# Sliding-window attention: transposed probabilities and values regrouped into plain 128-key tiles with a 16-key remainder, one PSUM bank per head

A Trainium2 kernel in raw Bass, reviewed for correctness before it was run.

## The reference

~~~python
import math
import jax, jax.numpy as jnp
from jax import lax
import numpy as np
D_MODEL = 2048
BATCH = 1
SEQ = 256
DEPTH = 2
N_MIXERS = 2
N_META = 16
BLOCK = 128
WINDOW = 128
A_HEAD_DIM = 64
A_Q_HEADS = D_MODEL // A_HEAD_DIM
A_KV_HEADS = A_Q_HEADS // 8
A_GROUP = A_Q_HEADS // A_KV_HEADS
A_WIDTH = A_Q_HEADS * A_HEAD_DIM
A_KV_WIDTH = A_KV_HEADS * A_HEAD_DIM
A_IN = 2 * A_WIDTH + 2 * A_KV_WIDTH
B_HEAD_DIM = 128
B_HEADS = D_MODEL // B_HEAD_DIM
B_WIDTH = B_HEADS * B_HEAD_DIM
B_IN = 4 * B_WIDTH
B_PAD = BLOCK - N_META
N_BUCKETS = 32
MAX_DISTANCE = 128
N_A_LAYERS = (DEPTH + 1) // 2
N_B_LAYERS = DEPTH // 2
DEEPNORM_ALPHA = (2.0 * DEPTH) ** 0.25
DEEPNORM_BETA = (8.0 * DEPTH) ** -0.25
LN_EPS = 1e-5
NEG = -1e30
kernel_name = "hybrid_swa_sink_stickbreak_deepnorm"
def layer_norm(x, g, b):
    xf = x.astype(jnp.float32)
    mu = jnp.mean(xf, axis=-1, keepdims=True)
    var = jnp.mean(jnp.square(xf - mu), axis=-1, keepdims=True)
    y = (xf - mu) * lax.rsqrt(var + LN_EPS) * g.astype(jnp.float32) + b.astype(jnp.float32)
    return y.astype(x.dtype)
def t5_bucket(dist):
    max_exact = N_BUCKETS // 2
    d = jnp.maximum(dist, 0)
    df = jnp.maximum(d, 1).astype(jnp.float32)
    large = max_exact + (jnp.log(df / max_exact) / math.log(MAX_DISTANCE / max_exact)
                         * (N_BUCKETS - max_exact)).astype(jnp.int32)
    large = jnp.minimum(large, N_BUCKETS - 1)
    return jnp.where(d < max_exact, d, large)
def head_bias(rel_bias, dist):
    return rel_bias[t5_bucket(dist)].astype(jnp.float32)
def sliding_window_sink_attention(q, k, v, sinks, rel_bias):
    f32 = jnp.float32
    b, L = q.shape[0], q.shape[1]
    n_blk = (L - N_META) // BLOCK
    q = q.reshape(b, L, A_KV_HEADS, A_GROUP, A_HEAD_DIM).astype(f32) * (A_HEAD_DIM ** -0.5)
    k = k.reshape(b, L, A_KV_HEADS, A_HEAD_DIM).astype(f32)
    v = v.reshape(b, L, A_KV_HEADS, A_HEAD_DIM).astype(f32)
    qm, km, vm = q[:, :N_META], k[:, :N_META], v[:, :N_META]
    qb = q[:, N_META:].reshape(b, n_blk, BLOCK, A_KV_HEADS, A_GROUP, A_HEAD_DIM)
    kb = k[:, N_META:].reshape(b, n_blk, BLOCK, A_KV_HEADS, A_HEAD_DIM)
    vb = v[:, N_META:].reshape(b, n_blk, BLOCK, A_KV_HEADS, A_HEAD_DIM)
    pad = ((0, 0), (1, 0), (0, 0), (0, 0), (0, 0))
    kl = jnp.concatenate([jnp.pad(kb, pad)[:, :-1], kb], axis=2)
    vl = jnp.concatenate([jnp.pad(vb, pad)[:, :-1], vb], axis=2)
    i = jnp.arange(BLOCK)
    c = jnp.arange(2 * BLOCK)
    d_loc = i[:, None] + BLOCK - c[None, :]
    ok_loc = (d_loc >= 0) & (d_loc < WINDOW)
    no_prev = (jnp.arange(n_blk)[:, None, None] == 0) & (c[None, None, :] < BLOCK)
    ok_loc = ok_loc[None] & ~no_prev
    bias_loc = jnp.moveaxis(head_bias(rel_bias, d_loc), -1, 0).reshape(
        A_KV_HEADS, A_GROUP, BLOCK, 2 * BLOCK)
    s_loc = jnp.einsum('bnqhgd,bnshd->bnhgqs', qb, kl) + bias_loc
    s_loc = jnp.where(ok_loc[:, None, None], s_loc, NEG)
    qpos = N_META + jnp.arange(n_blk)[:, None] * BLOCK + i[None, :]
    d_meta = qpos[..., None] - jnp.arange(N_META)
    bias_meta = head_bias(rel_bias, d_meta).reshape(
        n_blk, BLOCK, N_META, A_KV_HEADS, A_GROUP).transpose(0, 3, 4, 1, 2)
    s_meta = jnp.einsum('bnqhgd,bshd->bnhgqs', qb, km) + bias_meta
    sink_logit = sinks.astype(f32).reshape(A_KV_HEADS, A_GROUP, 1, 1)
    sink = jnp.broadcast_to(sink_logit, s_meta.shape[:-1] + (1,))
    p = jax.nn.softmax(jnp.concatenate([s_meta, s_loc, sink], axis=-1), axis=-1)
    o = (jnp.einsum('bnhgqs,bshd->bnqhgd', p[..., :N_META], vm)
         + jnp.einsum('bnhgqs,bnshd->bnqhgd', p[..., N_META:N_META + 2 * BLOCK], vl))
    o = o.reshape(b, n_blk * BLOCK, A_WIDTH)
    d_mm = jnp.arange(N_META)[:, None] - jnp.arange(N_META)[None, :]
    bias_mm = jnp.moveaxis(head_bias(rel_bias, d_mm), -1, 0).reshape(
        A_KV_HEADS, A_GROUP, N_META, N_META)
    s_mm = jnp.einsum('bqhgd,bshd->bhgqs', qm, km) + bias_mm
    s_mm = jnp.where(d_mm >= 0, s_mm, NEG)
    sink_m = jnp.broadcast_to(sink_logit, s_mm.shape[:-1] + (1,))
    p_mm = jax.nn.softmax(jnp.concatenate([s_mm, sink_m], axis=-1), axis=-1)
    o_m = jnp.einsum('bhgqs,bshd->bqhgd', p_mm[..., :N_META], vm).reshape(b, N_META, A_WIDTH)
    return jnp.concatenate([o_m, o], axis=1)
def stick_breaking_attention(q, k, v):
    f32 = jnp.float32
    b, L = q.shape[0], q.shape[1]
    n_blk = (L - N_META) // BLOCK
    q = q.reshape(b, L, B_HEADS, B_HEAD_DIM).astype(f32) * (B_HEAD_DIM ** -0.5)
    k = k.reshape(b, L, B_HEADS, B_HEAD_DIM).astype(f32)
    v = v.reshape(b, L, B_HEADS, B_HEAD_DIM).astype(f32)
    kpad = ((0, 0), (B_PAD, 0), (0, 0), (0, 0))
    kp = jnp.pad(k, kpad)
    vp = jnp.pad(v, kpad)
    kpos = jnp.arange((n_blk + 1) * BLOCK) - B_PAD
    upper = (jnp.arange(BLOCK)[:, None] >= jnp.arange(BLOCK)[None, :]).astype(f32)
    def block_out(qblk, qpos, n_kb):
        nq = qblk.shape[1]
        kk = kp[:, :n_kb * BLOCK]
        vv = vp[:, :n_kb * BLOCK]
        pos = kpos[:n_kb * BLOCK]
        z = jnp.einsum('bqhd,bshd->bhqs', qblk, kk)
        visible = (pos[None, :] >= 0) & (pos[None, :] < qpos[:, None])
        sp = jnp.where(visible, jax.nn.softplus(z), 0.0).reshape(b, B_HEADS, nq, n_kb, BLOCK)
        tw = jnp.einsum('bhqks,sj->bhqkj', sp, upper, precision=lax.Precision.HIGHEST)
        tot = tw[..., 0]
        later = lax.cumsum(tot, axis=3, reverse=True) - tot
        tail = (tw + later[..., None]).reshape(b, B_HEADS, nq, n_kb * BLOCK)
        w = jnp.exp(jnp.where(visible, z - tail, -jnp.inf))
        return jnp.einsum('bhqs,bshd->bqhd', w, vv)
    outs = [block_out(q[:, :N_META], jnp.arange(N_META), 1)]
    for n in range(n_blk):
        start = N_META + n * BLOCK
        qpos = start + jnp.arange(BLOCK)
        outs.append(block_out(q[:, start:start + BLOCK], qpos, n + 2))
    return jnp.concatenate(outs, axis=1).reshape(b, L, B_WIDTH)
def branch_a(h, w_in, sinks, w_out, rel_bias):
    z = h @ w_in
    q, k, v, gate = jnp.split(
        z, [A_WIDTH, A_WIDTH + A_KV_WIDTH, A_WIDTH + 2 * A_KV_WIDTH], axis=-1)
    o = sliding_window_sink_attention(q, k, v, sinks, rel_bias).astype(h.dtype)
    return (o * jax.nn.silu(gate)) @ w_out
def branch_b(h, w_in, w_out):
    z = h @ w_in
    q, k, v, gate = jnp.split(z, [B_WIDTH, 2 * B_WIDTH, 3 * B_WIDTH], axis=-1)
    o = stick_breaking_attention(q, k, v).astype(h.dtype)
    return (o * jax.nn.silu(gate)) @ w_out
def setup_inputs(seed: int = 0) -> dict:
    key = jax.random.key(seed)
    ks = jax.random.split(key, 10)
    f32 = jnp.float32
    nrm = jax.random.normal
    x = nrm(ks[0], (BATCH, SEQ, D_MODEL), f32)
    meta_tokens = nrm(ks[1], (N_META, D_MODEL), f32)
    rel_bias = 0.5 * nrm(ks[2], (N_BUCKETS, A_Q_HEADS), f32)
    w_in_a = nrm(ks[3], (N_A_LAYERS, D_MODEL, A_IN), f32) * D_MODEL ** -0.5
    sinks_a = 0.5 * nrm(ks[4], (N_A_LAYERS, A_Q_HEADS), f32)
    w_out_a = nrm(ks[5], (N_A_LAYERS, A_WIDTH, D_MODEL), f32) * (A_WIDTH ** -0.5 * DEEPNORM_BETA)
    w_in_b = nrm(ks[6], (N_B_LAYERS, D_MODEL, B_IN), f32) * D_MODEL ** -0.5
    w_out_b = nrm(ks[7], (N_B_LAYERS, B_WIDTH, D_MODEL), f32) * (B_WIDTH ** -0.5 * DEEPNORM_BETA)
    ln_g = 1.0 + 0.02 * nrm(ks[8], (DEPTH, D_MODEL), f32)
    ln_b = 0.02 * nrm(ks[9], (DEPTH, D_MODEL), f32)
    return {"x": x, "meta_tokens": meta_tokens, "rel_bias": rel_bias,
            "w_in_a": w_in_a, "sinks_a": sinks_a, "w_out_a": w_out_a,
            "w_in_b": w_in_b, "w_out_b": w_out_b, "ln_g": ln_g, "ln_b": ln_b}
def reference(x, meta_tokens, rel_bias, w_in_a, sinks_a, w_out_a, w_in_b, w_out_b, ln_g, ln_b):
    b = x.shape[0]
    meta = jnp.broadcast_to(meta_tokens.astype(x.dtype)[None], (b, N_META, D_MODEL))
    h = jnp.concatenate([meta, x], axis=1)
    for i in range(DEPTH):
        j = i // N_MIXERS
        if i % N_MIXERS == 0:
            y = branch_a(h, w_in_a[j], sinks_a[j], w_out_a[j], rel_bias)
        else:
            y = branch_b(h, w_in_b[j], w_out_b[j])
        h = layer_norm(DEEPNORM_ALPHA * h + y, ln_g[i], ln_b[i])
    return h[:, N_META:]
_drawn_inputs = setup_inputs
def setup_inputs(seed=0):
    import zlib
    import numpy as np
    out = dict(_drawn_inputs(seed))
    spreads = {}
    factors = {'rel_bias': 3.276, 'sinks_a': 35.307}
    for name, (base, spread) in spreads.items():
        noise = np.random.default_rng([zlib.crc32(name.encode()), seed]).standard_normal(out[name].shape)
        drawn = base * np.exp(spread * noise) if base else spread * noise
        out[name] = __import__('jax').numpy.asarray(drawn.astype(out[name].dtype))
    for name, factor in factors.items():
        out[name] = (out[name] * factor).astype(out[name].dtype)
    return out
~~~

## The kernel before

This version passed the check below.

Parts that the change does not touch are left out, as marked.

~~~python
import numpy as np
import concourse.bass as bass
from concourse import mybir
from contextlib import ExitStack
D = 2048
META = 16
SEQ = 256
T = META + SEQ
BLK = 128
KT = D // 128
HALF = KT // 2
CW = 256
ALPHA = (2.0 * 2) ** 0.25
EPS = 1e-5
NEG = -1e30
A_HD = 64
A_SCALE = A_HD ** -0.5
B_SCALE = 128 ** -0.5
N_BUCKETS = 32
LOC = 384
TAB = LOC + T
SW = 272 + 144 + 16
B_K1, B_K2, B_Z = 256, 400, 416
B_Q1, B_Q2 = BLK - META, SEQ - META
P_K, P_V, P_Q0 = 0, 1, 2
A_ITERS = 8
P_OUT_A = P_Q0 + 2 * A_ITERS
P_B = P_OUT_A + D // CW
B_ITERS = 8
P_OUT_B = P_B + 4 * B_ITERS
N_PAIRS = P_OUT_B + D // CW
N_CHUNKS = 2 * N_PAIRS
RAW_SLOTS = 2
SPLIT_SLOTS = 4
WORK = 2 * 2 * D
def trunk(nc, xT, chunks, rel_bias, sinks, onehot, tab_mask, consts, ln_cols, ln_rows, table, out):
    f32, f32r = mybir.dt.float32, mybir.dt.float32r
    ALU, ACT, AX = mybir.AluOpType, mybir.ActivationFunctionType, mybir.AxisListType
    with ExitStack() as ctx:
        def sb(name, shape, dt=f32):
            return ctx.enter_context(nc.sbuf_tensor(name, shape, dt))
        def sem(name):
            return ctx.enter_context(nc.semaphore(name))
# ... lines 44 to 67 left out
        work = sb("work", [128, WORK])
        def carve(sizes):
            at, views = 0, {}
            for name, shape in sizes:
                n = int(np.prod(shape))
                v = work[:, at:at + n]
                if len(shape) == 2:
                    v = v.rearrange("p (a b) -> p a b", b=shape[1])
                if len(shape) == 3:
                    v = v.rearrange("p (a b c) -> p a b c", b=shape[1], c=shape[2])
                views[name] = v
                at += n
            assert at <= WORK, (at, WORK)
            return views
        a = carve([("q", (2, T)), ("gate", (2, T)), ("og", (T,)), ("kT", (2, T)), ("V", (2, 256)), ("VM", (256,)),
                   ("V_cur", (2, 128)), ("VM_cur", (128,)), ("bias", (4, SW)), ("t", (4, SW)),
                   ("ptx", (2, 400)), ("pty", (512,)), ("neg_sink", (A_ITERS * 12,))])
        neg_sink = a["neg_sink"]
        setup = carve([("skip", (4000,)), ("onehot", (TAB,)), ("mask", (TAB,)), ("rel", (N_BUCKETS,)),
                       ("consts", (6, 128)), ("tab", (TAB,)), ("sink", (A_ITERS * 12,))])
        ln = carve([("skip", (3400,)), ("shift", (T,)), ("pair", (T,)), ("c_sum", (T,)), ("sq_sum", (T,)),
                    ("sq", (2, T)), ("mu", (T,)), ("mu2", (T,)), ("rstd", (T,)), ("var", (T,))])
        b = carve([("q", (2, SEQ)), ("kT", (2, T)), ("vT", (2, T)), ("V", (2, 384)),
                   ("w", (2, B_Z)), ("sp", (2, B_Z)), ("gate", (2, SEQ)), ("og", (SEQ,))])
        f = carve([("r", (2, D)), ("gb", (2, D))])
        bank = [ctx.enter_context(nc.psum_tensor(f"bank{n}", [128, 512], f32)) for n in range(8)]
        acc = bank[0:2]
        scores = bank[2:4]
        ptx_bank, pty_bank, o_a = bank[4:6], bank[6], bank[7]
        z_bank, o_b = bank[2:4], bank[5:7]
        last_acc = (bank[2:4], bank[4:6])
        k_acc_0 = bank[5:7]
        raw_loaded = [sem(f"raw_loaded{s}") for s in range(RAW_SLOTS)]
        hi_ready, lo_ready, half_used = sem("hi_ready"), sem("lo_ready"), sem("half_used")
        tile_full = [sem("tile_full0"), sem("tile_full1")]
        tile_free = [sem("tile_free0"), sem("tile_free1")]
        x_loaded = [sem(f"x_loaded{n}") for n in range(5)]
        first_loaded = [sem(f"first_loaded{n}") for n in range(6)]
# ... lines 106 to 121 left out
        ln_step, normed, h_offset = sem("ln_step"), sem("normed"), sem("h_offset")
        prepared_rows, mu_copied, rows_centred = sem("prepared_rows"), sem("mu_copied"), sem("rows_centred")
        z_ready, sp_abs, sp_exp, sp_ln = sem("z_ready"), sem("sp_abs"), sem("sp_exp"), sem("sp_ln")
        sp_ready, sp_hi_ready, sp_lo_ready = sem("sp_ready"), sem("sp_hi_ready"), sem("sp_lo_ready")
        tail_ready, vtb_ready, vb_copied = sem("tail_ready"), sem("vtb_ready"), sem("vb_copied")
        gateb_exp, gateb_den, rs_guess = sem("gateb_exp"), sem("gateb_den"), sem("rs_guess")
        ht_ready, r_ready, rows_loaded = sem("ht_ready"), sem("r_ready"), sem("rows_loaded")
        summed, fin_step, out_ready, stored = sem("summed"), sem("fin_step"), sem("out_ready"), sem("stored")
        centred, last_full, last_rows = sem("centred"), sem("last_full"), sem("last_rows")
        PT_A, PV_A, O_A = 2 * 3 * A_ITERS, 4 * A_ITERS, 2 * A_ITERS
        block = ctx.enter_context(nc.Block())
        X_PARTS = ((0, 2), (2, 4), (4, 8), (8, 12), (12, 16))
        X_A = len(X_PARTS)
        W_PARTS = ((0, 0, 2), (0, 2, 4), (0, 4, 6), (0, 6, 8), (1, 0, 4), (1, 4, 8))
        @block.sync
        def _(sp):
            def load(n, slot):
                sp.dma_start(raw[:, slot, :, :].rearrange("p t c -> p (t c)"), chunks[n]) \
                  .then_inc(raw_loaded[slot], 16)
            for n, (chunk, lo, hi) in enumerate(W_PARTS):
                loaded = first_loaded[n] if hi < HALF else raw_loaded[chunk]
                sp.dma_start(raw[:, chunk, lo:hi, :].rearrange("p t c -> p (t c)"),
                             chunks[chunk][:, lo * CW:hi * CW]).then_inc(loaded, 16)
            with sp.Fori(1, N_CHUNKS // RAW_SLOTS) as r:
                for s in range(RAW_SLOTS):
# ... lines 147 to 155 left out
        def _(pe):
            mm = nc.tensor.matmul
            def project(P, m_hi, m_lo, cols, x_from=None, between=None, token_major=False, k_outer=False,
                        late=None):
                for half in range(2):
# ... lines 161 to 167 left out
                    for u, k in order:
# ... lines 169 to 190 left out
                        for n, (l, r) in enumerate(terms):
                            last = mm(o, l, r, start=(kt == 0 and n == 0), stop=(kt == KT - 1 and n == 2))
                        if half == 0 and (u, k) == order[-1]:
                            last.then_inc(half_used, 1)
                        if kt == KT - 1:
                            last.then_inc(tile_full[u], 1)
                    if half == 0 and between:
                        between()
            ALL, SEQ_COLS = slice(0, T), slice(META, T)
            project(P_K, x_hi, x_lo, ALL, x_from=(x_lo_ready, [lo for lo, _ in X_PARTS]), k_outer=True)
            pe.wait_ge(setup_loaded, 16 * 5)
            mm(pty_bank[0:32, 0:LOC], setup["rel"][0:32, :], setup["onehot"][0:32, 0:LOC],
               start=True, stop=True)
            mm(o_a[0:32, 0:T], setup["rel"][0:32, :], setup["onehot"][0:32, LOC:TAB],
               start=True, stop=True).then_inc(tab_psum, 1)
            project(P_V, x_hi, x_lo, ALL)
            def values_a():
                pe.wait_ge(banks_cleared, 2)
                pe.wait_ge(consts_loaded, 16 * 3)
                for u in range(2):
                    turn_value_a(u)
            def turn_value_a(u):
                pe.wait_ge(tile_free[u], P_V + 1)
                vT = a["gate"][:, u, :]
                nc.tensor.transpose(ptx_bank[u][:, 0:128], vT[:, 16:144], ident[:])
                nc.tensor.transpose(ptx_bank[u][:, 128:256], vT[:, 144:272], ident[:])
                nc.tensor.transpose(ptx_bank[u][0:16, 256:384], vT[:, 0:16], ident[:]).then_inc(vt_ready, 1)
            project(P_Q0, x_hi, x_lo, ALL, between=values_a)
            def scores_of(i, u):
                if u == 0:
                    pe.wait_ge(k_staged, 2 * (i + 1))
                    pe.wait_ge(q_lo_ready, i + 1)
                if u or not (isinstance(i, int) and i == 0):
                    pe.wait_ge(scores_read, 2 * (4 * i + 2 * u))
                for rows, (lo, n), q_cut in ((128, (0, 272), slice(0, 128)), (128, (272, 144), slice(128, 256)),
                                             (16, (416, 16), slice(256, 272))):
                    for step, (q, k) in enumerate(((q_hi, k_hi_cur), (q_hi, k_lo_cur), (q_lo, k_hi_cur))):
                        for h2 in range(2):
                            part = slice(64 * h2, 64 * h2 + 64)
                            m = mm(scores[h2][0:rows, lo:lo + n], q[part, u, q_cut], k[part, 0:n],
                                   start=(step == 0), stop=(step == 2))
                            if rows == 16 and step == 2:
                                m.then_inc(scores_ready, 1)
            def turn_a(i, pair):
                n = 2 * i + pair
                for b in range(2):
                    c = 2 * pair + b
                    x, y, t = ptx_bank[b], pty_bank[0:16, 256 * b:256 * b + 256], a["t"][:, c, :]
                    pe.wait_ge(probs_ready, 3 * (4 * i + c + 1))
                    if b == 0 and not (isinstance(n, int) and n == 0):
                        pe.wait_ge(pt_copied, 3 * n)
                    nc.tensor.transpose(y[:, 0:128], t[:, 0:16], ident[:])
                    nc.tensor.transpose(y[:, 128:256], t[:, 272:288], ident[:])
                    nc.tensor.transpose(x[:, 0:128], t[:, 16:144], ident[:])
                    nc.tensor.transpose(x[:, 128:256], t[:, 288:416], ident[:])
                    nc.tensor.transpose(x[0:16, 384:400], t[0:16, 416:432], ident[0:16, 0:16])
                    nc.tensor.transpose(x[:, 256:384], t[:, 144:272], ident[:]).then_inc(pt_ready, 1)
            def value_a(i, pair):
                n = 2 * i + pair
                if pair == 0:
                    pe.wait_ge(v_staged, 2 * (i + 1))
                if not (isinstance(n, int) and n == 0):
                    pe.wait_ge(o_read, n)
                pe.wait_ge(pt_copied, 3 * (n + 1))
                for step in range(4):
                    for b in range(2):
                        cols = slice(64 * b, 64 * b + 64)
                        x, y, o = a["ptx"][:, b, :], a["pty"][0:16, 256 * b:256 * b + 256], o_a[cols, 0:T]
                        lo, n, l, r = ((0, 256, a["VM_cur"][0:16, cols], y),
                                       (256, 16, a["VM_cur"][0:16, cols], x[0:16, 384:400]),
                                       (0, 256, a["V_cur"][:, 0, cols], x[:, 0:256]),
                                       (0, 128, a["V_cur"][:, 1, cols], x[:, 256:384]))[step]
                        m = mm(o[:, lo:lo + n], l, r, start=(step == 0), stop=(step == 3))
                        if step == 3:
                            m.then_inc(pv_done, 1)
            project(P_Q0 + 1, x_hi, x_lo, ALL, between=lambda: [scores_of(0, u) for u in range(2)])
            def body_a(i, last):
                Pg = P_Q0 + 2 * i
                project(Pg, x_hi, x_lo, ALL, between=lambda: turn_a(i - 1, 0))
                value_a(i - 1, 0)
                scores_of(i, 0)
                turn_a(i - 1, 1)
                scores_of(i, 1)
# ... lines 274 to 284 left out
            def shift_mean():
                pe.wait_ge(pair_sum, 1)
                mm(bank[2][:, 0:T], mean_w[:], ln["pair"], start=True, stop=True).then_inc(mean_ready, 1)
            project(P_OUT_A + 1, og_hi, og_lo, ALL, between=shift_mean)
            with pe.Fori(1, 3) as j:
# ... lines 290 to 306 left out
            def scores_b(i):
                for u in range(2):
                    pe.wait_ge(tile_free[u], P_B + 4 * i + 2)
                    z, q, k = z_bank[u], b["q"][:, u, :], b["kT"][:, u, :]
                    if u == 0:
                        pe.wait_ge(pt_copied, PT_A + 2 * i)
                    mm(z[:, 0:B_K1], k[:, 0:128], q, start=True, stop=False)
                    mm(z[:, B_K1:B_K2], k[:, 128:256], q[:, B_Q1:SEQ], start=False, stop=False)
# ... lines 315 to 330 left out
            def turn_values(i):
                for u in range(2):
                    pe.wait_ge(tile_free[u], P_B + 4 * i + 3)
                    if u == 0:
                        pe.wait_ge(o_read, O_A + 2 * i)
                    v, o = b["vT"][:, u, :], o_b[u]
                    nc.tensor.transpose(o[:, 0:128], v[:, 0:128], ident[:])
                    nc.tensor.transpose(o[:, 128:256], v[:, 128:256], ident[:])
                    nc.tensor.transpose(o[:, 256:384], v[:, T - 128:T], ident[:]).then_inc(vtb_ready, 1)
            def attend_b(i):
                pe.wait_ge(pt_copied, PT_A + 2 * (i + 1))
                pe.wait_ge(vb_copied, 2 * (i + 1))
                for u in range(2):
# ... lines 344 to 348 left out
            def queries_and_keys_0():
                for half in range(2):
                    for k in range(HALF):
                        kt = half * HALF + k
                        for pair in range(2):
                            P = P_B + pair
# ... lines 355 to 357 left out
                            if kt == 0:
                                for u in range(2):
                                    pe.wait_ge(*((tile_free[u], P_B), (pt_copied, PT_A))[pair])
                            if pair == 0:
                                pe.wait_ge(x_lo_ready, X_A + kt + 1)
# ... lines 363 to 374 left out
            def body_b(i):
                P = P_B + 4 * i
# ... lines 377 to 390 left out
            def residual_rows():
                pe.wait_ge(h_offset, 1)
                pe.wait_ge(o_read, O_A + KT)
                pe.wait_ge(pt_copied, PT_A + 2 * B_ITERS)
                for n in range(8):
                    j, tg = n // 4, n % 4
# ... lines 397 to 401 left out
                    m.then_inc(ht_ready, 1)
                pe.wait_ge(og_lo_ready, O_A + KT)
            pe.wait_ge(og_lo_ready, O_A + HALF)
            project(P_OUT_B, og_hi, og_lo, None, token_major=True, between=residual_rows)
            project(P_OUT_B + 1, og_hi, og_lo, None, token_major=True)
# ... lines 407 to 426 left out
        def _(act):
            A = nc.scalar.activation
# ... lines 429 to 431 left out
            def split_hi(P, half):
                slot = 2 * half_slot(P) + half
                act.wait_ge(raw_loaded[half], 16 * (P + 1))
                wait_slot_free(act, P, half)
                A(w_hi[:, slot, :, :], raw[:, half, :, :], ACT.Copy).then_inc(hi_ready, 1)
            def evac(P, u, dst, cols, scale=1.0):
                act.wait_ge(tile_full[u], P + 1)
                A(dst, acc[u][:, cols], ACT.Copy, scale=scale).then_inc(tile_free[u], 1)
            def x_part(n):
                act.wait_ge(x_loaded[n], 16)
                cut = slice(*X_PARTS[n])
                A(x_hi[:, cut, :], h[:, cut, :], ACT.Copy).then_inc(x_hi_ready, 1)
            def guess_rstd(y, v, ready, at, done):
                act.wait_ge(ready, at)
# ... lines 446 to 466 left out
            for dst, lo, n in ((ident_r, 0, 128), (mask_r, 128, 256 + 2 * META), (neg_upper_r, 512, 128),
                               (neg_ones_r, 640, 128)):
                A(dst[:], flat[:, lo:lo + n], ACT.Copy).then_inc(consts_ready, 1)
            for u in range(2):
                evac(P_K, u, a["kT"][:, u, :], slice(0, T))
            split_hi(2, 0)
            split_hi(2, 1)
            for u in range(2):
                evac(P_V, u, a["gate"][:, u, :], slice(0, T))
            split_hi(3, 0)
            for u in range(2):
                act.wait_ge(vt_ready, u + 1)
                A(a["V"][:, :, u * 128:(u + 1) * 128],
                  ptx_bank[u][:, 0:256].rearrange("p (a b) -> p a b", b=128), ACT.Copy).then_inc(v_copied, 1)
                A(a["VM"][0:16, u * 128:(u + 1) * 128], ptx_bank[u][0:16, 256:384], ACT.Copy).then_inc(v_copied, 1)
            split_hi(3, 1)
            def queries(P, i):
                if not (isinstance(i, int) and i == 0):
                    act.wait_ge(q_lo_ready, i)
                for u in range(2):
                    evac(P, u, backwards(a["q"][:, u, :]), slice(0, T), A_SCALE)
            def queries_hi(i):
                act.wait_ge(tile_free[1], P_Q0 + 1 if isinstance(i, int) and i == 0 else P_Q0 + 2 * i)
                A(q_hi, a["q"], ACT.Copy).then_inc(q_hi_ready, 1)
            queries(P_Q0, 0)
            queries_hi(0)
            split_hi(4, 0)
            split_hi(4, 1)
            def exps(i, between=None):
                act.wait_ge(shift_step, 2 * (i + 1))
                for c in range(4):
                    if between and c == 1:
                        between()
                    for s, (lo, n, rows) in enumerate(((0, 272, 128), (272, 144, 128), (416, 16, 16))):
                        col = 4 * s + c
                        t = a["t"][0:rows, c, lo:lo + n]
                        A(t, t, ACT.Exp, bias=neg_max[0:rows, col:col + 1],
                          accum_out=row_sum[0:rows, col:col + 1]).then_inc(probs_exp, 1)
                A(sink_exp, sink_shift, ACT.Exp).then_inc(probs_exp, 1)
            def copies(i, pair):
                n = 2 * i + pair
                if not (isinstance(n, int) and n == 0):
                    act.wait_ge(pv_done, 2 * n)
                for b in range(2):
                    act.wait_ge(pt_ready, 2 * n + b + 1)
                    A(a["ptx"][:, b, :], ptx_bank[b][:, 0:400], ACT.Copy).then_inc(pt_copied, 1)
                A(a["pty"][0:16, :], pty_bank[0:16, :], ACT.Copy).then_inc(pt_copied, 1)
            def gate_tanh(P, i):
                for u in range(2):
                    act.wait_ge(tile_full[u], P + 1)
                    if not (isinstance(i, int) and i == 0):
                        act.wait_ge(o_read, 2 * i)
                    A(a["gate"][:, u, :], acc[u][:, 0:T], ACT.Tanh, scale=0.5).then_inc(gate_exp, 1)
            def gated_hi(i, pair):
                act.wait_ge(o_read, 2 * i + pair + 1)
                A(og_hi[:, 2 * i + pair, :], a["og"], ACT.Copy).then_inc(og_hi_ready, 1)
            split_hi(5, 0)
            exps(0, between=lambda: queries(P_Q0 + 1, 1))
# ... lines 525 to 561 left out
            act.wait_ge(mean_ready, 1)
            A(ln["shift"], bank[2][:, 0:T], ACT.Copy, scale=float(D // CW)).then_inc(shift_ready, 1)
            for u in range(2):
                square(0, u, c_ready, u + 1)
            with act.Fori(0, 3) as j:
                for p in range(2):
                    P = P_OUT_A + 1 + 2 * j + p
# ... lines 569 to 575 left out
            act.wait_ge(mean_ready, 2)
            A(ln["mu"], bank[2][:, 0:T], ACT.Copy).then_inc(mu_copied, 1)
            guess_rstd(ln["rstd"], ln["var"], ln_step, 4, 0)
            def rounded(n):
                for u in range(2):
                    t = 2 * n + u
                    act.wait_ge(normed, t + 1)
                    A(x_hi[:, t, :], h[:, t, :], ACT.Identity, bias=ln_gb_at(ln_gb, 1, t)).then_inc(x_hi_ready, 1)
            rounded(0)
            with act.Fori(1, 3) as n:
# ... lines 586 to 589 left out
            def body_b(i):
                P = P_B + 4 * i
# ... lines 592 to 598 left out
                for u in range(2):
                    act.wait_ge(tile_full[u], P + 2)
                    A(b["kT"][:, u, :], k_acc[u][:, 0:T], ACT.Copy).then_inc(tile_free[u], 1)
                if isinstance(i, int):
                    split_hi(P + 2, 1)
# ... lines 604 to 607 left out
                parts = [(z_bank[u][:, 0:B_Z], b["w"][:, u, :]) for u in range(2)]
                act.wait_ge(pv_done, PV_A + 2 * i)
                for n, (z, w) in enumerate(parts):
                    act.wait_ge(z_ready, 2 * i + n + 1)
# ... lines 612 to 615 left out
                for n, (z, w) in enumerate(parts):
                    act.wait_ge(sp_exp, 2 * i + n + 1)
                    A(w, w, ACT.Ln, bias=1.0).then_inc(sp_ln, 1)
                for u in range(2):
                    act.wait_ge(sp_ready, 2 * i + u + 1)
                    A(sp_hi[:, u, :], b["sp"][:, u, :], ACT.Copy).then_inc(sp_hi_ready, 1)
                if isinstance(i, int):
                    split_hi(P + 3, 1)
# ... lines 624 to 626 left out
                for n, (z, w) in enumerate(parts):
                    act.wait_ge(tail_ready, 2 * i + n + 1)
                    A(w, z, ACT.Exp).then_inc(pt_copied, 1)
                for u in range(2):
                    act.wait_ge(vtb_ready, 2 * i + u + 1)
                    A(b["V"][:, u, :], o_b[u][:, 0:384], ACT.Copy).then_inc(vb_copied, 1)
                for u in range(2):
                    act.wait_ge(tile_full[u], P + 3 + 1)
                    A(b["gate"][:, u, :], acc[u][:, 0:SEQ], ACT.Exp, scale=-1.0).then_inc(gateb_exp, 1)
                split_hi(P + 5, 1)
                for u in range(2):
                    act.wait_ge(o_read, O_A + 2 * i + u + 1)
                    A(og_hi[:, 2 * i + u, 0:SEQ], b["og"], ACT.Copy).then_inc(og_hi_ready, 1)
            body_b(0)
            with act.Fori(1, B_ITERS) as i:
                body_b(i)
            act.wait_ge(og_lo_ready, O_A + KT)
            act.dma_start(f["gb"], ln_rows.to_broadcast([128, 2, D])).then_inc(rows_loaded, 16)
            for n in range(8):
# ... lines 646 to 656 left out
        def _(dve):
            V = nc.vector
# ... lines 659 to 662 left out
                V.tensor_tensor(w_lo[:, slot, :, :], raw[:, half, :, :], w_hi[:, slot, :, :].bitcast(f32),
                                ALU.subtract).then_inc(lo_ready, 1)
            def x_rest(n):
                cut = slice(*X_PARTS[n])
                dve.wait_ge(x_hi_ready, n + 1)
                V.tensor_tensor(x_lo[:, cut, :], h[:, cut, :], x_hi[:, cut, :].bitcast(f32), ALU.subtract) \
                 .then_inc(x_lo_ready, 1)
            V.memset(small[:], 0.0).then_inc(sink_ready, 1)
            for n in range(2):
                V.memset(ptx_bank[n][:, 384:400], 0.0).then_inc(banks_cleared, 1)
            def first_part_lo(n):
                chunk, lo, hi = W_PARTS[n]
                if hi == HALF:
                    dve.wait_ge(raw_loaded[chunk], 16)
                    dve.wait_ge(hi_ready, chunk + 1)
                else:
                    dve.wait_ge(first_loaded[n], 16)
                    dve.wait_ge(first_hi, n + 1 - chunk)
                V.tensor_tensor(w_lo[:, chunk, lo:hi, :], raw[:, chunk, lo:hi, :],
                                w_hi[:, chunk, lo:hi, :].bitcast(f32), ALU.subtract) \
                 .then_inc(lo_ready if hi == HALF else first_lo, 1)
# ... lines 684 to 686 left out
            first_part_lo(3)
            x_rest(3)
            first_part_lo(4)
            first_part_lo(5)
            x_rest(4)
            for P, half in ((1, 0), (1, 1)):
                split_lo(P, half)
            dve.wait_ge(setup_loaded, 16 * 5)
            dve.wait_ge(tab_psum, 1)
            V.tensor_tensor(setup["tab"][0:32, 0:LOC], pty_bank[0:32, 0:LOC], setup["mask"][0:32, 0:LOC],
                            ALU.add).then_inc(tab_ready, 1)
            V.tensor_tensor(setup["tab"][0:32, LOC:TAB], o_a[0:32, 0:T], setup["mask"][0:32, LOC:TAB],
                            ALU.add).then_inc(tab_ready, 1)
            V.tensor_scalar(neg_sink, setup["sink"], -1.0, None, ALU.mult).then_inc(sink_ready, 1)
            def queries_lo(i):
                dve.wait_ge(q_hi_ready, i + 1)
                V.tensor_tensor(q_lo, a["q"], q_hi.bitcast(f32), ALU.subtract).then_inc(q_lo_ready, 1)
            for P, half in ((2, 0), (2, 1), (3, 0), (3, 1)):
                split_lo(P, half)
# ... lines 706 to 709 left out
            BLOCKS = ((0, 272, 128), (272, 144, 128), (416, 16, 16))
            def row_maxima(i):
                dve.wait_ge(bias_loaded, 80 * (i + 1))
                for c in range(4):
                    if c % 2 == 0 and not (isinstance(i, int) and i == 0):
                        dve.wait_ge(pt_ready, 4 * i - 2 + c)
                    dve.wait_ge(scores_ready, 4 * i + c + 1)
                    V.tensor_tensor(a["t"][:, c, 0:416], scores[c % 2][:, 0:416], a["bias"][:, c, 0:416],
                                    ALU.add).then_inc(scores_read, 1)
                    V.tensor_tensor(a["t"][0:16, c, 416:432], scores[c % 2][0:16, 416:432],
                                    a["bias"][0:16, c, 416:432], ALU.add).then_inc(scores_read, 1)
                dve.wait_ge(scores_read, 8 * (i + 1))
                for s, (lo, n, rows) in enumerate(BLOCKS):
# ... lines 723 to 745 left out
            def gated(P, i, pair):
                dve.wait_ge(pv_done, 4 * i + 2 * pair + 2)
                dve.wait_ge(tile_free[pair], P + 1)
                if pair or not (isinstance(i, int) and i == 0):
                    dve.wait_ge(og_lo_ready, 2 * i + pair)
                V.scalar_tensor_tensor(a["og"], backwards(o_a[:, 0:T]), 0.5, a["gate"][:, pair, :],
                                       ALU.mult, ALU.mult).then_inc(o_read, 1)
            def gated_lo(i, pair):
                t = 2 * i + pair
                dve.wait_ge(o_read, t + 1)
                dve.wait_ge(og_hi_ready, t + 1)
                V.tensor_tensor(og_lo[:, t, :], a["og"], og_hi[:, t, :].bitcast(f32),
                                ALU.subtract).then_inc(og_lo_ready, 1)
            row_maxima(0)
            split_lo(4, 1)
            split_lo(5, 0)
            normalise(0)
            queries_lo(1)
            split_lo(5, 1)
            def body_a(i, last):
                Pg = P_Q0 + 2 * i
                split_lo(Pg + 2, 0)
                gates(Pg, i - 1)
# ... lines 769 to 843 left out
            for u in range(2):
                combined(P_B - 1, u, KT - 2 + u)
            def newton(y, v, tmp, step, at):
                V.tensor_tensor(tmp, v, y, ALU.mult).then_inc(step, 1)
                dve.wait_ge(step, at + 1)
                V.scalar_tensor_tensor(tmp, tmp, -0.5, y, ALU.mult, ALU.mult).then_inc(step, 1)
                dve.wait_ge(step, at + 2)
                V.scalar_tensor_tensor(y, tmp, 1.5, y, ALU.add, ALU.mult).then_inc(step, 1)
                dve.wait_ge(step, at + 3)
            dve.wait_ge(mu_copied, 1)
            V.tensor_tensor(ln["mu2"], ln["mu"], ln["mu"], ALU.mult).then_inc(ln_step, 1)
# ... lines 855 to 893 left out
            def body_b(i):
                P = P_B + 4 * i
# ... lines 896 to 898 left out
                parts = [(z_bank[u][:, 0:B_Z], b["w"][:, u, :], b["sp"][:, u, :]) for u in range(2)]
                dve.wait_ge(pt_copied, PT_A + 2 * i)
                for n, (z, w, s) in enumerate(parts):
                    dve.wait_ge(sp_ln, 2 * i + n + 1)
# ... lines 903 to 907 left out
                for u in range(2):
                    dve.wait_ge(tile_full[u], P + 3)
                    V.tensor_copy(b["vT"][:, u, :], acc[u][:, 0:T]).then_inc(tile_free[u], 1)
                if isinstance(i, int):
                    for p, half in ahead:
# ... lines 913 to 915 left out
                for u in range(2):
# ... lines 917 to 919 left out
                    dve.wait_ge(gateb_den, 4 * i + 2 * u + 1)
                    V.reciprocal(b["gate"][:, u, :], b["gate"][:, u, :]).then_inc(gateb_den, 1)
                    dve.wait_ge(gateb_den, 4 * i + 2 * u + 2)
                    V.tensor_tensor(b["gate"][:, u, :], acc[u][:, 0:SEQ], b["gate"][:, u, :], ALU.mult) \
                     .then_inc(tile_free[u], 1)
                split_lo(P + 5, 1)
                for u in range(2):
                    dve.wait_ge(pv_done, PV_A + 2 * i + u + 1)
                    dve.wait_ge(tile_free[u], P + 4)
                    dve.wait_ge(og_lo_ready, O_A + 2 * i + u)
                    V.tensor_tensor(b["og"], o_b[u][:, 0:SEQ], b["gate"][:, u, :], ALU.mult).then_inc(o_read, 1)
                    dve.wait_ge(o_read, O_A + 2 * i + u + 1)
                    dve.wait_ge(og_hi_ready, O_A + 2 * i + u + 1)
                    V.tensor_tensor(og_lo[:, 2 * i + u, 0:SEQ], b["og"], og_hi[:, 2 * i + u, 0:SEQ].bitcast(f32),
                                    ALU.subtract).then_inc(og_lo_ready, 1)
# ... lines 935 to 944 left out
            with dve.Fori(0, 3) as j:
                for p in range(2):
                    P = P_OUT_B + 2 * j + p
# ... lines 948 to 968 left out
            def normalise_tokens(u, cs):
                def step(c, second):
                    cut = slice(c * 512, (c + 1) * 512)
                    r = f["r"][:, u, cut]
# ... lines 973 to 994 left out
        def _(pool):
            pool.dma_start(setup["rel"][0:32, :], rel_bias).then_inc(setup_loaded, 16)
            pool.dma_start(setup["onehot"][0:32, :], onehot).then_inc(setup_loaded, 16)
            pool.dma_start(setup["mask"][0:32, :], tab_mask).then_inc(setup_loaded, 16)
            pool.dma_start(setup["consts"], consts[:, 0:6, :]).then_inc(setup_loaded, 16)
            pool.dma_start(setup["sink"], sinks.to_broadcast([128, A_ITERS * 12])).then_inc(setup_loaded, 16)
            pool.dma_start(ident[:], consts[:, 0, :]).then_inc(consts_loaded, 16)
            pool.dma_start(mean_w[:], consts[:, 6, :]).then_inc(consts_loaded, 16)
            pool.dma_start(ln_gb[:], ln_cols).then_inc(consts_loaded, 16)
            pool.wait_ge(tab_ready, 2)
            pool.dma_start(bass.AP(table, 0, [[TAB, 32], [1, TAB]]), setup["tab"][0:32, :]).then_inc(tab_stored, 16)
            pool.wait_ge(tab_stored, 16)
            def stage(i, first):
                ax = i // 4
                if first:
                    pool.wait_ge(tile_free[0], P_K + 1)
                    pool.wait_ge(tile_free[1], P_K + 1)
                else:
                    pool.wait_ge(scores_ready, 4 * i)
                pool.tensor_copy(k_hi_cur, a["kT"][:, ax, :]).then_inc(k_staged, 1)
                pool.wait_ge(k_staged, 2 * i + 1)
                if not first:
                    pool.wait_ge(scores_read, 8 * i)
                def hankel(dst, at, rows, cols):
                    src = bass.AP(table, 4 * i * TAB + at, [[1, rows], [TAB, 4], [1, cols]])
                    pool.dma_start(dst, src).then_inc(bias_loaded, 16)
                bt = a["bias"]
                hankel(bt[:, :, 16:272], 0, 128, 256)
                hankel(bt[:, :, 288:416], 128, 128, 128)
                hankel(bt[:, :, 0:16], LOC, 128, 16)
                hankel(bt[:, :, 272:288], LOC + 128, 128, 16)
                hankel(bt[0:16, :, 416:432], 240, 16, 16)
                pool.tensor_tensor(k_lo_cur, a["kT"][:, ax, :], k_hi_cur.bitcast(f32), ALU.subtract) \
                    .then_inc(k_staged, 1)
                if first:
                    pool.wait_ge(v_copied, 4)
                else:
                    pool.wait_ge(pv_done, 4 * i)
                V4 = a["V"].rearrange("p a (x c) -> p a x c", c=128)
                VM4 = a["VM"].rearrange("p (x c) -> p x c", c=128)
                pool.tensor_copy(a["V_cur"], V4[:, :, ax, :]).then_inc(v_staged, 1)
                pool.tensor_copy(a["VM_cur"][0:16, :], VM4[0:16, ax, :]).then_inc(v_staged, 1)
            stage(0, True)
            with pool.Fori(1, A_ITERS) as i:
                stage(i, False)
            pool.wait_ge(x_lo_ready, X_A + KT)
            offset = ln_gb[:, 1, :].rearrange("p (t a) -> p t a", a=1).to_broadcast([128, KT, T])
            pool.tensor_tensor(h[:], h[:], offset, ALU.add).then_inc(h_offset, 1)
def backwards(ap):
    (p, n), (step, count) = ap.ap
    return bass.AP(ap.tensor, ap.offset + step * (count - 1), [[p, n], [-step, count]])
def both(ap, apart):
    (p, n), (step, count) = ap.ap
# ... lines 1048 to 1058 left out
def kernel(**inputs):
# ... lines 1060 to 1095 left out
    arrays = {
# ... lines 1097 to 1099 left out
        "sinks": np.concatenate([np.tile(sinks[heads[4 * i:4 * i + 4]], 3) for i in range(8)])[None, :],
# ... lines 1101 to 1108 left out
    aps = {k: nc.dram_tensor(k, v.shape, f32, kind="ExternalInput").ap() for k, v in arrays.items()}
    table = nc.dram_tensor("bias_table", (32, TAB), f32, kind="Internal")
    out = nc.dram_tensor("out", (SEQ, D), f32, kind="ExternalOutput").ap()
# ... lines 1112 to 1116 left out
~~~

## The change

The change regroups the keys of the sliding-window layer into tiles 0:128, 128:256 and 256:272, in place of a separate meta tile and two local tiles. Queries are stored in reverse, so the last 16 keys of each block are seen only by its first 16 query columns. Those corners therefore become 16x16 products with the identity. All transposed probabilities of a head fit in one 432-column bank, so each pair needs two PSUM copies instead of three and three value matmuls per head instead of four. Zeroed rows pad the corners so that every value matmul contracts over all 128 partitions.

~~~diff
--- before.py
+++ after.py
@@ -19,8 +19,9 @@
 N_BUCKETS = 32
 LOC = 384
 TAB = LOC + T
 SW = 272 + 144 + 16
+PT_M, PT_K1, PT_T, PT_K2 = 256, 272, 400, 416
 B_K1, B_K2, B_Z = 256, 400, 416
 B_Q1, B_Q2 = BLK - META, SEQ - META
 P_K, P_V, P_Q0 = 0, 1, 2
 A_ITERS = 8
@@ -78,11 +79,11 @@
                 views[name] = v
                 at += n
             assert at <= WORK, (at, WORK)
             return views
-        a = carve([("q", (2, T)), ("gate", (2, T)), ("og", (T,)), ("kT", (2, T)), ("V", (2, 256)), ("VM", (256,)),
-                   ("V_cur", (2, 128)), ("VM_cur", (128,)), ("bias", (4, SW)), ("t", (4, SW)),
-                   ("ptx", (2, 400)), ("pty", (512,)), ("neg_sink", (A_ITERS * 12,))])
+        a = carve([("q", (2, T)), ("gate", (2, T)), ("og", (T,)), ("kT", (2, T)), ("V", (2, 256)), ("VL", (256,)),
+                   ("V_cur", (2, 128)), ("VL_cur", (128,)), ("bias", (4, SW)), ("t", (4, SW)),
+                   ("pt", (2, SW)), ("neg_sink", (A_ITERS * 12,))])
         neg_sink = a["neg_sink"]
         setup = carve([("skip", (4000,)), ("onehot", (TAB,)), ("mask", (TAB,)), ("rel", (N_BUCKETS,)),
                        ("consts", (6, 128)), ("tab", (TAB,)), ("sink", (A_ITERS * 12,))])
         ln = carve([("skip", (3400,)), ("shift", (T,)), ("pair", (T,)), ("c_sum", (T,)), ("sq_sum", (T,)),
@@ -92,9 +93,9 @@
         f = carve([("r", (2, D)), ("gb", (2, D))])
         bank = [ctx.enter_context(nc.psum_tensor(f"bank{n}", [128, 512], f32)) for n in range(8)]
         acc = bank[0:2]
         scores = bank[2:4]
-        ptx_bank, pty_bank, o_a = bank[4:6], bank[6], bank[7]
+        pt_bank, tab_bank, o_a = bank[4:6], bank[6], bank[7]
         z_bank, o_b = bank[2:4], bank[5:7]
         last_acc = (bank[2:4], bank[4:6])
         k_acc_0 = bank[5:7]
         raw_loaded = [sem(f"raw_loaded{s}") for s in range(RAW_SLOTS)]
@@ -127,9 +128,9 @@
         gateb_exp, gateb_den, rs_guess = sem("gateb_exp"), sem("gateb_den"), sem("rs_guess")
         ht_ready, r_ready, rows_loaded = sem("ht_ready"), sem("r_ready"), sem("rows_loaded")
         summed, fin_step, out_ready, stored = sem("summed"), sem("fin_step"), sem("out_ready"), sem("stored")
         centred, last_full, last_rows = sem("centred"), sem("last_full"), sem("last_rows")
-        PT_A, PV_A, O_A = 2 * 3 * A_ITERS, 4 * A_ITERS, 2 * A_ITERS
+        PT_A, PV_A, O_A = 2 * 2 * A_ITERS, 4 * A_ITERS, 2 * A_ITERS
         block = ctx.enter_context(nc.Block())
         X_PARTS = ((0, 2), (2, 4), (4, 8), (8, 12), (12, 16))
         X_A = len(X_PARTS)
         W_PARTS = ((0, 0, 2), (0, 2, 4), (0, 4, 6), (0, 6, 8), (1, 0, 4), (1, 4, 8))
@@ -198,9 +199,9 @@
                         between()
             ALL, SEQ_COLS = slice(0, T), slice(META, T)
             project(P_K, x_hi, x_lo, ALL, x_from=(x_lo_ready, [lo for lo, _ in X_PARTS]), k_outer=True)
             pe.wait_ge(setup_loaded, 16 * 5)
-            mm(pty_bank[0:32, 0:LOC], setup["rel"][0:32, :], setup["onehot"][0:32, 0:LOC],
+            mm(tab_bank[0:32, 0:LOC], setup["rel"][0:32, :], setup["onehot"][0:32, 0:LOC],
                start=True, stop=True)
             mm(o_a[0:32, 0:T], setup["rel"][0:32, :], setup["onehot"][0:32, LOC:TAB],
                start=True, stop=True).then_inc(tab_psum, 1)
             project(P_V, x_hi, x_lo, ALL)
@@ -211,11 +212,11 @@
                     turn_value_a(u)
             def turn_value_a(u):
                 pe.wait_ge(tile_free[u], P_V + 1)
                 vT = a["gate"][:, u, :]
-                nc.tensor.transpose(ptx_bank[u][:, 0:128], vT[:, 16:144], ident[:])
-                nc.tensor.transpose(ptx_bank[u][:, 128:256], vT[:, 144:272], ident[:])
-                nc.tensor.transpose(ptx_bank[u][0:16, 256:384], vT[:, 0:16], ident[:]).then_inc(vt_ready, 1)
+                nc.tensor.transpose(pt_bank[u][:, 0:128], vT[:, 0:128], ident[:])
+                nc.tensor.transpose(pt_bank[u][:, 128:256], vT[:, 128:256], ident[:])
+                nc.tensor.transpose(pt_bank[u][0:16, 256:384], vT[:, 256:272], ident[:]).then_inc(vt_ready, 1)
             project(P_Q0, x_hi, x_lo, ALL, between=values_a)
             def scores_of(i, u):
                 if u == 0:
                     pe.wait_ge(k_staged, 2 * (i + 1))
@@ -234,35 +235,34 @@
             def turn_a(i, pair):
                 n = 2 * i + pair
                 for b in range(2):
                     c = 2 * pair + b
-                    x, y, t = ptx_bank[b], pty_bank[0:16, 256 * b:256 * b + 256], a["t"][:, c, :]
+                    x, t = pt_bank[b], a["t"][:, c, :]
                     pe.wait_ge(probs_ready, 3 * (4 * i + c + 1))
                     if b == 0 and not (isinstance(n, int) and n == 0):
-                        pe.wait_ge(pt_copied, 3 * n)
-                    nc.tensor.transpose(y[:, 0:128], t[:, 0:16], ident[:])
-                    nc.tensor.transpose(y[:, 128:256], t[:, 272:288], ident[:])
-                    nc.tensor.transpose(x[:, 0:128], t[:, 16:144], ident[:])
-                    nc.tensor.transpose(x[:, 128:256], t[:, 288:416], ident[:])
-                    nc.tensor.transpose(x[0:16, 384:400], t[0:16, 416:432], ident[0:16, 0:16])
-                    nc.tensor.transpose(x[:, 256:384], t[:, 144:272], ident[:]).then_inc(pt_ready, 1)
+                        pe.wait_ge(pt_copied, 2 * n)
+                    nc.tensor.transpose(x[:, 0:128], t[:, 0:128], ident[:])
+                    nc.tensor.transpose(x[:, 128:PT_M], t[:, 272:400], ident[:])
+                    nc.tensor.transpose(x[:, PT_K1:PT_T], t[:, 128:256], ident[:])
+                    mm(x[0:16, PT_M:PT_K1], t[:, 416:432], ident[:, 0:16], start=True, stop=True)
+                    mm(x[0:16, PT_T:PT_K2], t[:, 400:416], ident[:, 0:16], start=True, stop=True)
+                    mm(x[0:16, PT_K2:SW], t[:, 256:272], ident[:, 0:16], start=True, stop=True).then_inc(pt_ready, 1)
             def value_a(i, pair):
                 n = 2 * i + pair
                 if pair == 0:
                     pe.wait_ge(v_staged, 2 * (i + 1))
                 if not (isinstance(n, int) and n == 0):
                     pe.wait_ge(o_read, n)
-                pe.wait_ge(pt_copied, 3 * (n + 1))
-                for step in range(4):
+                pe.wait_ge(pt_copied, 2 * (n + 1))
+                for step in range(3):
                     for b in range(2):
                         cols = slice(64 * b, 64 * b + 64)
-                        x, y, o = a["ptx"][:, b, :], a["pty"][0:16, 256 * b:256 * b + 256], o_a[cols, 0:T]
-                        lo, n, l, r = ((0, 256, a["VM_cur"][0:16, cols], y),
-                                       (256, 16, a["VM_cur"][0:16, cols], x[0:16, 384:400]),
-                                       (0, 256, a["V_cur"][:, 0, cols], x[:, 0:256]),
-                                       (0, 128, a["V_cur"][:, 1, cols], x[:, 256:384]))[step]
-                        m = mm(o[:, lo:lo + n], l, r, start=(step == 0), stop=(step == 3))
-                        if step == 3:
+                        x, o = a["pt"][:, b, :], o_a[cols, 0:T]
+                        n, l, r = ((T, a["V_cur"][:, 0, cols], x[:, 0:PT_K1]),
+                                   (144, a["V_cur"][:, 1, cols], x[:, PT_K1:PT_K2]),
+                                   (16, a["VL_cur"][:, cols], x[:, PT_K2:SW]))[step]
+                        m = mm(o[:, 0:n], l, r, start=(step == 0), stop=(step == 2))
+                        if step == 2:
                             m.then_inc(pv_done, 1)
             project(P_Q0 + 1, x_hi, x_lo, ALL, between=lambda: [scores_of(0, u) for u in range(2)])
             def body_a(i, last):
                 Pg = P_Q0 + 2 * i
@@ -476,10 +476,10 @@
             split_hi(3, 0)
             for u in range(2):
                 act.wait_ge(vt_ready, u + 1)
                 A(a["V"][:, :, u * 128:(u + 1) * 128],
-                  ptx_bank[u][:, 0:256].rearrange("p (a b) -> p a b", b=128), ACT.Copy).then_inc(v_copied, 1)
-                A(a["VM"][0:16, u * 128:(u + 1) * 128], ptx_bank[u][0:16, 256:384], ACT.Copy).then_inc(v_copied, 1)
+                  pt_bank[u][:, 0:256].rearrange("p (a b) -> p a b", b=128), ACT.Copy).then_inc(v_copied, 1)
+                A(a["VL"][0:16, u * 128:(u + 1) * 128], pt_bank[u][0:16, 256:384], ACT.Copy).then_inc(v_copied, 1)
             split_hi(3, 1)
             def queries(P, i):
                 if not (isinstance(i, int) and i == 0):
                     act.wait_ge(q_lo_ready, i)
@@ -508,10 +508,9 @@
                 if not (isinstance(n, int) and n == 0):
                     act.wait_ge(pv_done, 2 * n)
                 for b in range(2):
                     act.wait_ge(pt_ready, 2 * n + b + 1)
-                    A(a["ptx"][:, b, :], ptx_bank[b][:, 0:400], ACT.Copy).then_inc(pt_copied, 1)
-                A(a["pty"][0:16, :], pty_bank[0:16, :], ACT.Copy).then_inc(pt_copied, 1)
+                    A(a["pt"][:, b, :], pt_bank[b][:, 0:SW], ACT.Copy).then_inc(pt_copied, 1)
             def gate_tanh(P, i):
                 for u in range(2):
                     act.wait_ge(tile_full[u], P + 1)
                     if not (isinstance(i, int) and i == 0):
@@ -668,9 +667,10 @@
                 V.tensor_tensor(x_lo[:, cut, :], h[:, cut, :], x_hi[:, cut, :].bitcast(f32), ALU.subtract) \
                  .then_inc(x_lo_ready, 1)
             V.memset(small[:], 0.0).then_inc(sink_ready, 1)
             for n in range(2):
-                V.memset(ptx_bank[n][:, 384:400], 0.0).then_inc(banks_cleared, 1)
+                V.memset(pt_bank[n][:, PT_M:SW], 0.0).then_inc(banks_cleared, 1)
+            V.memset(a["VL_cur"], 0.0).then_inc(banks_cleared, 1)
             def first_part_lo(n):
                 chunk, lo, hi = W_PARTS[n]
                 if hi == HALF:
                     dve.wait_ge(raw_loaded[chunk], 16)
@@ -692,9 +692,9 @@
             for P, half in ((1, 0), (1, 1)):
                 split_lo(P, half)
             dve.wait_ge(setup_loaded, 16 * 5)
             dve.wait_ge(tab_psum, 1)
-            V.tensor_tensor(setup["tab"][0:32, 0:LOC], pty_bank[0:32, 0:LOC], setup["mask"][0:32, 0:LOC],
+            V.tensor_tensor(setup["tab"][0:32, 0:LOC], tab_bank[0:32, 0:LOC], setup["mask"][0:32, 0:LOC],
                             ALU.add).then_inc(tab_ready, 1)
             V.tensor_tensor(setup["tab"][0:32, LOC:TAB], o_a[0:32, 0:T], setup["mask"][0:32, LOC:TAB],
                             ALU.add).then_inc(tab_ready, 1)
             V.tensor_scalar(neg_sink, setup["sink"], -1.0, None, ALU.mult).then_inc(sink_ready, 1)
@@ -755,8 +755,11 @@
                 dve.wait_ge(o_read, t + 1)
                 dve.wait_ge(og_hi_ready, t + 1)
                 V.tensor_tensor(og_lo[:, t, :], a["og"], og_hi[:, t, :].bitcast(f32),
                                 ALU.subtract).then_inc(og_lo_ready, 1)
+            dve.wait_ge(tab_stored, 16)
+            V.memset(a["t"][:, :, 416:SW], 0.0).then_inc(banks_cleared, 1)
+            dve.wait_ge(banks_cleared, 4)
             row_maxima(0)
             split_lo(4, 1)
             split_lo(5, 0)
             normalise(0)
@@ -1026,15 +1029,16 @@
                 hankel(bt[0:16, :, 416:432], 240, 16, 16)
                 pool.tensor_tensor(k_lo_cur, a["kT"][:, ax, :], k_hi_cur.bitcast(f32), ALU.subtract) \
                     .then_inc(k_staged, 1)
                 if first:
+                    pool.wait_ge(banks_cleared, 3)
                     pool.wait_ge(v_copied, 4)
                 else:
                     pool.wait_ge(pv_done, 4 * i)
                 V4 = a["V"].rearrange("p a (x c) -> p a x c", c=128)
-                VM4 = a["VM"].rearrange("p (x c) -> p x c", c=128)
+                VL4 = a["VL"].rearrange("p (x c) -> p x c", c=128)
                 pool.tensor_copy(a["V_cur"], V4[:, :, ax, :]).then_inc(v_staged, 1)
-                pool.tensor_copy(a["VM_cur"][0:16, :], VM4[0:16, ax, :]).then_inc(v_staged, 1)
+                pool.tensor_copy(a["VL_cur"][0:16, :], VL4[0:16, ax, :]).then_inc(v_staged, 1)
             stage(0, True)
             with pool.Fori(1, A_ITERS) as i:
                 stage(i, False)
             pool.wait_ge(x_lo_ready, X_A + KT)
~~~

## The check

The check is the build for the chip, then a run in the instruction-level simulator with its race detector on. The run must end, and the outputs must be finite and agree with the reference within bounds. The ways it can end:

A. it passes
B. a data race: two accesses to the same memory (SBUF, PSUM or DRAM) that nothing orders, a PSUM bank conflict among them
C. a semaphore race: a wait that different increments can meet, or an increment or clear that is not ordered with a wait and can change what the wait sees
D. deadlock or hang: instructions wait on each other for ever, whether the build finds the cycle, the simulator stops, or the run times out
E. NaN or inf turns up in an output or on the way
F. wrong values: finite, but they differ from the reference by more than the check allows
G. a read of memory that was never written or still holds another tile's data, or an access out of bounds
H. the build refuses the kernel: no space, an operand or instruction that the hardware rules do not allow, or a check of the builder such as low-precision accumulation
I. the chip stops the program with an error

## The review, before the run

**Index mapping.** Query column j holds token 271-j.
- Block 2 is columns 0:128, block 1 is 128:256 and meta is 256:272.
- Step 0 multiplies `V_cur[:, 0]` by `x[:, 0:272]`: block 2, block 1 and meta on keys 0:128.
- Step 1 covers `x[:, 272:416]`, output columns 0:144: block 2 on keys 128:256, then block 1's first 16 queries on keys 128:144. Those queries are tokens 143..128; query 16 is token 127 and cannot see key 128.
- Step 2 gives keys 256:272 to tokens 271..256, the only ones that see them.
- The value transposes `vT[:, 0:128]`, `[128:256]` and `[256:272]` use the same tiles. Safe.

**Padding rows, the place deserving least trust.** Rows 16:128 of bank columns 256:272 and 400:432 must be zero, because they meet real V rows.
- `V.memset(pt_bank[n][:, PT_M:SW], 0.0)` clears 256:432, and PE waits `banks_cleared` 2 before its first write there.
- `turn_value_a` then writes only rows 0:16 of 256:384.
- Columns 272:400 are fully rewritten by a transpose on every pair. The corner matmuls write rows 0:16 only.
- `start=True` clears written-bits, not data, as the Trainium skill's PSUM page says, so the zeros survive every trip. Nothing accumulates in these banks.

**`VL_cur`.** DVE zeroes it at kernel start. Pool waits `banks_cleared` 3 before copying rows 0:16, and PE waits `v_staged`. Later stages wait `pv_done` at 4i. Safe.

**NaN through the identity.** `t[:, 416:432]` is now read on all 128 partitions, and rows 16:128 were never written by the scores. `V.memset(a["t"][:, :, 416:SW], 0.0)` precedes `row_maxima(0)` and is fenced by `dve.wait_ge(banks_cleared, 4)`. The visible score and exp code writes only rows 0:16 there afterwards.

**Aliasing of that memset.** `t` starts at column 4784, so the strips are 5200, 5632, 6064 and 6496, each 16 wide.
- 5200 lies in `mask` (4656..5312), read by DVE before `tab_ready`.
- 5632 and 6064 lie in `consts` (5344..6112), read by ACT. Those copies precede `split_hi(2, 0)`, whose result DVE consumes in `split_lo(2, 0)` before the memset.
- 6496 lies in `tab` (6112..6768), read by the Pool DMA. `dve.wait_ge(tab_stored, 16)` covers it.

**Layout.** `pt` is 6512..7376 and `neg_sink` is 7376..7472. Setup ends at 6864, and 7472 is below 8192. The early `VL_cur` write at 2928..3056 lies below setup's 4000. Safe.

**Counts.**
- `pt_copied` gains 2 per pair: 2·2·8 = 32 = `PT_A`. The waits `2 * n` and `2 * (n + 1)` match, and the phase-B waits shown go through `PT_A`.
- `pt_ready` still gains 1 per head on the last PE read of `t`, so DVE's `4 * i - 2 + c` still protects `t`.
- `pv_done` still gains 2 per pair, on step 2.
- `banks_cleared` is raised only by DVE, in order: 2, then 3, then 4. Each threshold has one meaning.

**PSUM conflicts.** PE refills a pair's banks after `pt_copied` 2n. ACT reads after `pt_ready`. `o_a` keeps its `o_read` and `pv_done` pairing. Its two heads occupy different quadrants, so their start flags do not disturb each other. Bank 6 now serves only the table, read long before phase B reuses it.

**Deadlock.** DVE's new `tab_stored` wait adds no cycle: Pool needs only `tab_ready` first, and `row_maxima` already waited on bias loads issued after it. Pool's wait on the initial memsets is met early.

**Operands and numerics.** The corner matmuls are fp32 with K=128, M=16, N=16. The widest value matmul has N=272, below 512. A probability times the identity is unchanged, and only the summation order moves.

**Residual risk.** An omitted line could still name `ptx_bank` or a literal `3 *` wait. Nothing shown suggests it.

Chances: A 0.89, B 0.03, C 0.01, D 0.01, E 0.015, F 0.02, G 0.01, H 0.01, I 0.005.

Forecast: A

## The result

The version passed the check. It also gave the right result on a Trainium2 chip.

## Why

The main risk is padding. The old code contracted only the 16 live rows in places, as in `a["VM_cur"][0:16, cols]`. The new value matmuls contract all 128 partitions, so rows 16:128 of every corner must be harmless on each of the 16 pairs.

**Bank corners.** Columns 256:272 and 400:432 carry 16 live rows. Rows 16:128 of the first two corners meet real V rows and must be exactly zero. `V.memset(pt_bank[n][:, PT_M:SW], 0.0)` clears 256:432, and PE's first write there follows `pe.wait_ge(banks_cleared, 2)`. After that, `turn_value_a` writes `pt_bank[u][0:16, 256:384]` and the corner matmuls write `x[0:16, ...]`. The only full-height write that this layer's printed code then makes above column 256 is the transpose into `x[:, PT_K1:PT_T]`, which is 272:400 and refills it whole. The Trainium skill's PSUM page says a starting matmul clears written-bits and leaves unwritten bytes alone, so one clear lasts all pairs. A clear that still covered only 384:400 would have left 256:272 and 400:432 unwritten in rows 16:128 (not run).

**The corner of `t`.** `mm(x[0:16, PT_M:PT_K1], t[:, 416:432], ident[:, 0:16], ...)` now reads rows 16:128, which scores and exps never write. The identity has zeros there, so any finite content would do; NaN would not. The strips fall in the setup area at 5200, 5632, 6064 and 6496. The first lies in `mask` and the last in `tab`, and setup writes those only in rows 0:32. The simulator would hold NaN below, hence `V.memset(a["t"][:, :, 416:SW], 0.0)`.

That memset must come late, because the DMA that stores the table reads `tab`. `dve.wait_ge(tab_stored, 16)` orders it. The `consts` strips are free once DVE has passed `split_lo(2, 0)`, which follows ACT's constant copies. Placed beside the early memsets, it would have raced with the setup loads or wiped constants (not run).

**`VL_cur`.** DVE zeroes all rows, Pool fills rows 0:16 after `pool.wait_ge(banks_cleared, 3)`, and PE waits for `v_staged`. Had PE's count of 2 been used there, that wait would not have covered the third memset. Pool's earlier `pool.wait_ge(tab_ready, 2)`, raised by later DVE instructions, may cover it anyway; no run separates the two.

**Counts.** `copies` raises `pt_copied` twice per pair: 8 trips, 2 pairs, 32 in all, equal to `PT_A`. With `PT_A` left at 48, PE in `queries_and_keys_0` would wait for 48. The later increments come from ACT in `body_b`, after `act.wait_ge(z_ready, ...)`, behind PE's own `scores_b`. That would be a hang (not run).

**Mapping.** Column j is token 271-j. Keys 256:272 are visible to j 0..15 only, and within block 1 keys 128:144 are visible to its first 16 columns only. So `ident[:, 0:16]` drops nothing but masked entries and the meta strip's padding rows. Step 0 covers all 272 output columns, so the narrower later steps add to columns already started.

No run with a guard removed is shown. Which of the guards are strictly needed, and how much time the change saves, stay open.

## On a chip

Here the chip run was also right, which settles this run. In general a simulator pass leaves open how a kernel behaves on memory left by an earlier one: the skill's PSUM page says data and written-bits persist across kernels, and by the code this version clears its padding rows itself instead of relying on initial content.

## The review in hindsight

The forecast was right. The deciding step was the padding check: "Columns 272:400 are fully rewritten by a transpose on every pair. The corner matmuls write rows 0:16 only." Together with the span of the memset, it shows the zero rows outlive every trip.

The second deciding step was "Aliasing of that memset". It placed the four strips of `t` by number against `mask`, `consts` and `tab`, and found the order that frees each one.

One point could have been sharper. The review did not separate corners that must be zero, the bank rows meeting real V, from rows of `t` that need only be finite, since the identity is zero there. It also said that bank columns 416:432 meet real V rows; they meet `VL_cur`, whose rows 16:128 are zero. The forecast did not depend on either point.

## What to carry to other kernels

When a change widens a contraction from a few live partitions to all 128, list every operand row it newly reads and find the write that makes it zero, or finite where the other operand is zero. Then check that no later write touches those rows on any trip. If the padding shares an address with earlier setup data, compute the offsets and find the wait that frees each overlap. When increments per trip change, recompute every wait and base constant that shares the semaphore, later phases included.
